# A change to a kernel

A Trainium2 kernel in raw Bass. Each change is traced through the code before it is run; then its result is given, and at the end why.

## The inputs

From the reference program:

~~~python
D_MODEL = 1024
BATCH = 1
SEQ = 128
DEPTH = 1
DEC_BATCH = 1
DEC_SEQ = 512
PAST_LEN = 128
GRID_W = 64
HEAD_DIM = 64
N_HEADS_A = D_MODEL // 2 // HEAD_DIM
N_KV_A = N_HEADS_A // 4
N_HEADS_B = D_MODEL // 2 // HEAD_DIM
N_KV_B = N_HEADS_B // 4
Q_A_W = N_HEADS_A * HEAD_DIM
KV_A_W = N_KV_A * HEAD_DIM
Q_B_W = N_HEADS_B * HEAD_DIM
KV_B_W = N_KV_B * HEAD_DIM
IN_W = Q_A_W + 2 * KV_A_W + Q_B_W + 2 * KV_B_W
MIX_W = Q_A_W + Q_B_W
BLOCK = 128
WINDOW = 128
ROPE_THETA = 10000.0
N_EXPERTS = 16
CAPACITY_FACTOR = 2
D_FF_EXPERT = D_MODEL
N_MOD = 6
EPS = 1e-6
NEG_INF = -1e30
kernel_name = 'hybrid_dit_prefix_gqa_swa_ec_moe_step'
_drawn_inputs = setup_inputs
def setup_inputs(seed: int = 0) -> dict:
    key = jax.random.key(seed)
    ks = jax.random.split(key, 24)
    f32 = jnp.float32
    def nrm(k, shape, scale=1.0):
        return jax.random.normal(k, shape, f32) * scale
    def gain(k, shape):
        return 1.0 + 0.05 * jax.random.normal(k, shape, f32)
    return {
        'x_prompt': nrm(ks[0], (BATCH, SEQ, D_MODEL)),
        'x_sample': nrm(ks[1], (DEC_BATCH, DEC_SEQ, D_MODEL)),
        'cache_a_k': nrm(ks[2], (DEC_BATCH, DEPTH, PAST_LEN, N_KV_A, HEAD_DIM)),
        'cache_a_v': nrm(ks[3], (DEC_BATCH, DEPTH, PAST_LEN, N_KV_A, HEAD_DIM)),
        'cache_b_k': nrm(ks[4], (DEC_BATCH, DEPTH, PAST_LEN, N_KV_B, HEAD_DIM)),
        'cache_b_v': nrm(ks[5], (DEC_BATCH, DEPTH, PAST_LEN, N_KV_B, HEAD_DIM)),
        'c': nrm(ks[6], (DEC_BATCH, D_MODEL)),
        'c_ctx': nrm(ks[7], (D_MODEL,)),
        'w_ada': nrm(ks[8], (DEPTH, D_MODEL, N_MOD * D_MODEL), 0.5 * D_MODEL ** -0.5),
        'b_ada': nrm(ks[9], (DEPTH, N_MOD * D_MODEL), 0.02),
        'g_pre_attn': gain(ks[10], (DEPTH, D_MODEL)),
        'w_in': nrm(ks[11], (DEPTH, D_MODEL, IN_W), D_MODEL ** -0.5),
        'g_qa': gain(ks[12], (DEPTH, HEAD_DIM)),
        'g_ka': gain(ks[13], (DEPTH, HEAD_DIM)),
        'sink_b': nrm(ks[14], (DEPTH, N_HEADS_B), 0.5),
        'w_out': nrm(ks[15], (DEPTH, MIX_W, D_MODEL), MIX_W ** -0.5),
        'g_post_attn': gain(ks[16], (DEPTH, D_MODEL)),
        'g_pre_ffn': gain(ks[17], (DEPTH, D_MODEL)),
        'w_router': nrm(ks[18], (DEPTH, D_MODEL, N_EXPERTS), D_MODEL ** -0.5),
        'w_gate': nrm(ks[19], (DEPTH, N_EXPERTS, D_MODEL, D_FF_EXPERT), D_MODEL ** -0.5),
        'w_up': nrm(ks[20], (DEPTH, N_EXPERTS, D_MODEL, D_FF_EXPERT), D_MODEL ** -0.5),
        'w_down': nrm(ks[21], (DEPTH, N_EXPERTS, D_FF_EXPERT, D_MODEL), D_FF_EXPERT ** -0.5),
        'g_post_ffn': gain(ks[22], (DEPTH, D_MODEL)),
    }
def setup_inputs(seed=0):
    import zlib
    import numpy as np
    out = dict(_drawn_inputs(seed))
    spreads = {}
    factors = {'g_qa': 3.173, 'sink_b': 8.0, 'g_post_ffn': 4.092}
    for name, (base, spread) in spreads.items():
        noise = np.random.default_rng([zlib.crc32(name.encode()), seed]).standard_normal(out[name].shape)
        drawn = base * np.exp(spread * noise) if base else spread * noise
        out[name] = jnp.asarray(drawn.astype(out[name].dtype))
    for name, factor in factors.items():
        out[name] = (out[name] * factor).astype(out[name].dtype)
    return out
~~~

## The kernel

This version passes the check below. Parts that the changes do not touch are left out, as marked.

~~~python
from contextlib import ExitStack
import numpy as np
import concourse.bass as bass
from concourse import mybir
F32 = mybir.dt.float32
F32R = mybir.dt.float32r
I32 = mybir.dt.int32
U32 = mybir.dt.uint32
ALU = mybir.AluOpType
ACT = mybir.ActivationFunctionType
AX = mybir.AxisListType
P = 128
D = 1024
KC = D // P
CTX = 128
LAT = 512
TILES = (CTX + LAT) // P
LT = LAT // P
TOK = CTX + LAT
DH = 64
HEADS = 8
PAIRS = HEADS // 2
E = 16
# ... lines 24 to 26 left out
HALF = D // 2
QUART = D // 4
N_MOD = 6
EPS = 1e-6
SLOTS = 6
UNIT = 4096
NEG = -1e30
CTX_ROWS = 4 * CTX + 4 * (CPAD - CAP_C)
UNITS = ([("ada", m, h) for m in (0, 1) for h in (0, 1)] + [("win", 0, 0), ("win", 1, 0)]
         + [("ada", m, h) for m in (2, 3) for h in (0, 1)] + [("ada", 4, 0), ("win", 2, 0)]
         + [("ada", 4, 1), ("ada", 5, 0), ("ada", 5, 1)] + [("wout", 0, h) for h in (0, 1)])
UNIT_SLOT = [1, 2, 3, 4, 5, 0, 2, 3, 4, 2, 3, 5, 4, 2, 3, 4, 5]
ADA_AFTER = {2: 2, 5: 3, 8: 4, 11: 5}
COLS = {0: 0, 1: 1, 3: 2, 4: 3}
OUT_ORDER = [1, 2, 3, 4, 0]
# ... lines 42 to 48 stand in the diff
    return max((v for v in range(u) if slot_of(v) == s), default=None)
KEY_AT = {-1: 2 * P, 0: 0, 1: P, 2: 3 * P, 3: 4 * P}
# ... lines 51 to 57 left out
def key_parts(g, t):
    if t == 0:
        return [(0, TOK, CTX)]
    first, n = KEY_AT[value_blocks(g, t)[0]], key_count(g, t)
# ... lines 62 to 64 left out
def build(nc, A, out):
    ctx = ExitStack()
    with ctx:
# ... lines 68 to 73 left out
        def sem(name):
            return ctx.enter_context(nc.semaphore(name))
# ... lines 76 to 78 left out
        ring = sb("ring", SLOTS * UNIT)
# ... lines 80 to 85 left out
        kt = sb("kt", 2 * 2 * (TOK + CTX))
# ... lines 87 to 89 left out
        ident = sb("ident", P)
        mod = sb("mod", N_MOD * QUART)
# ... lines 92 to 95 left out
        cvec = sb("cvec", 2 * KC)
# ... lines 97 to 106 left out
        x_in = reg1[:, :].rearrange("p (t d) -> p t d", t=TILES)
        hT = reg2.rearrange("p (c n) -> p c n", c=KC)
        attnT = reg1[:, :].rearrange("p (c n) -> p c n", c=KC)
        h2T = attnT
        xn = reg2.rearrange("p (t d) -> p t d", t=TILES)
        xr = reg3[:, :].rearrange("p (t d) -> p t d", t=TILES)
        total = xn
# ... lines 114 to 119 left out
        silu = reg3[:, 4352:4608].rearrange("p (c m) -> p c m", c=KC)
# ... lines 121 to 132 left out
        gate_rows = qt[:, 3072:3072 + 2 * D].rearrange("p (c n) -> p c n", c=2)
        cmod = colmod[:, :].rearrange("p (m c k) -> p m c k", m=4, c=2)
        modq = mod[:, :].rearrange("p (m n) -> p m n", m=N_MOD)
        ss1, ms1, rs1 = small[:, 0:5], small[:, 5:10], small[:, 10:15]
# ... lines 137 to 141 left out
        ssf, msf, rsf = small[:, 95:100], small[:, 100:105], small[:, 105:110]
# ... lines 143 to 150 left out
        row_l = kt[:, 1800:1800 + E + 2].bitcast(I32)
        row_c = kt[:, 1820:1820 + E + 2].bitcast(I32)
        g_l, g_c = kt[:, 1840:1840 + E], kt[:, 1856:1856 + E]
        get_l, get_c = kt[:, 1872:1873].bitcast(I32), kt[:, 1873:1874].bitcast(I32)
        put_l, put_c = kt[:, 1874:1875].bitcast(I32), kt[:, 1875:1876].bitcast(I32)
        xg_l, xg_c = reg1[:, 0:512], reg1[:, 512:768]
        xT_l = [v.rearrange("p (j h s) -> p j h s", j=4, h=2) for v in (reg1[:, 768:1280], kt[:, 2048:2560])]
        xT_c = [v.rearrange("p (j q s) -> p j q s", j=2, q=4) for v in (reg1[:, 1280:1536], kt[:, 2560:2816])]
        s_l, s_c = reg1[:, 1536:2048], reg1[:, 2048:2304]
        a_l, a_c = reg1[:, 2304:2816], reg1[:, 2816:3072]
# ... lines 161 to 167 stand in the diff
        ps = ctx.enter_context(nc.psum_tensor("ps", [P, 8, 512], F32))
        flat = ps[:, :, :].rearrange("p b n -> p (b n)")
# ... lines 170 to 174 left out
        def scores_of(u):
            g, h, t = HEAD_UNITS[u]
            n = key_count(g, t)
# ... lines 178 to 183 stand in the diff
            if k == 0 or s == 0:
                for g in (0, 1):
                    if k == 0:
                        src = cache[:, 2 * g * P:(2 * g + 1) * P]
                    elif t == 0:
                        src = kv_ctx[:, 256 * g:256 * g + P]
                    else:
                        src = rot[:, (k - 1) % 2, g * P:(g + 1) * P]
                    dst = split[:, b, 512 * g:512 * g + 512].rearrange("p (v r u d) -> p r v u d", v=2, r=2, u=2)
# ... lines 193 to 196 left out
        cond_in, early_in, consts_in = sem("cond_in"), sem("early_in"), sem("consts_in")
        x_loaded = [sem(f"x_loaded{t}") for t in range(TILES)]
# ... lines 199 to 202 left out
        silu_cleared, silu_ready = sem("silu_cleared"), sem("silu_ready")
        x_squared, x_mean, x_rstd, x_normed = sem("x_squared"), sem("x_mean"), sem("x_rstd"), sem("x_normed")
# ... lines 205 to 210 stand in the diff
        scores_done, negmax_ready, exp_done = sem("scores_done"), sem("negmax_ready"), sem("exp_done")
        sink_exp, probs_ready = sem("sink_exp"), sem("probs_ready")
# ... lines 213 to 227 left out
        put_copied, added_l, added_c = sem("put_copied"), sem("added_l"), sem("added_c")
        xe_turned, xe_scaled, xe_ready = sem("xe_turned"), sem("xe_scaled"), sem("xe_ready")
        gate_a, gate_b, up_a, up_b, down_a, down_b = (sem(n) for n in (
            "gate_a", "gate_b", "up_a", "up_b", "down_a", "down_b"))
        up_c, silu_done = sem("up_c"), sem("silu_done")
        act_l_ready, act_l_turned = sem("act_l_ready"), sem("act_l_turned")
        act_c_ready, act_c_turned = sem("act_c_ready"), sem("act_c_turned")
# ... lines 235 to 241 stand in the diff
        N_CONSTS = 17
        LOADS = [sum((2 if UNITS[v][:2] == ("win", 0) else 1) for v in range(len(UNITS)) if slot_of(v) == s)
# ... lines 244 to 246 left out
        def _(sp):
            sp.dma_start(cvec[:, :], A["c_columns"]).then_inc(cond_in, 16)
# ... lines 249 to 261 left out
            for u, (kind, m, h) in enumerate(UNITS):
                dst = ring_slot(slot_of(u))
# ... lines 264 to 270 stand in the diff
                if kind == "ada":
                    src = A["w_ada"][0].rearrange("(p c) n -> p c n", c=KC)[:, 4 * h:4 * h + 4, m * D:(m + 1) * D]
                    sp.dma_start(dst.rearrange("p (c n) -> p c n", c=4), src).then_inc(slot_in[slot_of(u)], 16)
                elif kind == "win":
                    w = A["w_in"][0].rearrange("(c p) n -> p c n", p=P)
                    d = dst.rearrange("p (c n) -> p c n", c=KC)
                    if m == 0:
                        sp.dma_start(d[:, :, 0:256], w[:, :, 512:768]).then_inc(slot_in[slot_of(u)], 16)
                        sp.dma_start(d[:, :, 256:512], w[:, :, 1280:1536]).then_inc(slot_in[slot_of(u)], 16)
                    else:
                        first = 0 if m == 1 else 768
                        sp.dma_start(d, w[:, :, first:first + 512]).then_inc(slot_in[slot_of(u)], 16)
                else:
                    src = A["w_out"][0].rearrange("(c p) n -> p c n", p=P)[:, 4 * h:4 * h + 4, :]
                    sp.dma_start(dst.rearrange("p (c n) -> p c n", c=4), src).then_inc(slot_in[slot_of(u)], 16)
            sp.wait_ge(qkT_ready, 3 * TILES + 1)
            sp.wait_ge(ada_done, N_MOD)
            sp.dma_start(masks, A["window_masks"].rearrange("a p j -> p a j")).then_inc(masks_in, 16)
            for t in range(TILES):
                src = A["x_prompt"][0] if t == 0 else A["x_sample"][0, (t - 1) * P:t * P]
                sp.dma_start(xr[:, t, :], src).then_inc(x_again, 16)
            def expert_weight(e, kind, half, s):
                w = (A["w_gate"], A["w_up"], A["w_down"])[kind]
                src = w[0].rearrange("e (c p) n -> e p c n", p=P)[e][:, 4 * half:4 * half + 4, :]
                sp.dma_start(ring_slot(s).rearrange("p (c n) -> p c n", c=4), src).then_inc(slot_in[s], 16)
            for s in range(SLOTS):
                sp.wait_ge(*freed[unit_before(len(UNITS), s)])
                if s == 0:
                    sp.wait_ge(pv_done, len(HEAD_UNITS) // 2)
                expert_weight(0, s // 2, s % 2, s)
            sp.wait_ge(scores_done, len(HEAD_UNITS))
            sp.wait_ge(rows_stored, 16 * TILES)
            sp.wait_ge(xn_turned, 2 * TILES)
            for half in (0, 1):
                expert_weight(1, 0, half, SLOTS + half)
            def refill(e, kind, odd=False):
                used = ((gate_a, gate_b), (up_a, up_b), (down_a, down_b))[kind]
                for half in (0, 1):
                    sp.wait_ge(used[half], e - 1 if kind == 0 else e)
                    expert_weight(e, kind, half, SLOTS + half if odd else 2 * kind + half)
            refill(2, 0)
            with sp.Fori(0, E // 2 - 2) as pair:
                for odd in (0, 1):
                    refill(pair * 2 + odd + 1, 1)
                    refill(pair * 2 + odd + 3, 0, odd=not odd)
                    refill(pair * 2 + odd + 1, 2)
            for e in range(E - 3, E):
                refill(e, 1)
# ... lines 319 to 330 stand in the diff
                loads = sum((2 if UNITS[v][:2] == ("win", 0) else 1) for v in range(u + 1) if slot_of(v) == slot_of(u))
                pe.wait_ge(slot_in[slot_of(u)], 16 * loads)
            def unit_at(u, c):
                return ring_slot(slot_of(u)).rearrange("p (c n) -> p c n", c=c)
            ada_units = [u for u, x in enumerate(UNITS) if x[0] == "ada"]
            win_units = [u for u, x in enumerate(UNITS) if x[0] == "win"]
            wout_units = [u for u, x in enumerate(UNITS) if x[0] == "wout"]
            def ada(m):
                if m:
                    pe.wait_ge(mod_ready, m)
                for h in (0, 1):
                    u = ada_units[2 * m + h]
                    landed(u)
                    w = unit_at(u, 4)
                    for c in range(4):
                        for q in range(4):
                            last = pe.matmul(ps[32 * q:32 * q + 32, 4, 0:QUART], silu[:, 4 * h + c, :],
                                             w[:, c, q * QUART:(q + 1) * QUART],
                                             start=(h == 0 and c == 0), stop=(h == 1 and c == 3))
                    last.then_inc(ada_done if h else ada_half, 1)
            def mod_columns(n, m):
                pe.wait_ge(mod_ready, m + 1)
                if n:
                    pe.wait_ge(modcol_ready, n)
# ... lines 355 to 376 stand in the diff
                s, t = divmod(i, TILES)
                if i == 1:
                    pe.wait_ge(ht_ready, KC)
# ... lines 380 to 382 left out
                    pe.wait_ge(nat_ready, i - 1)
# ... lines 384 to 391 stand in the diff
                last.then_inc(proj_done, 1)
            def turned_banks(k):
                return (2, 3) if k % 2 == 0 else (5, 6)
            def turn_qk(k):
                pe.wait_ge(split_ready, k + 1)
                if k < 2:
                    pe.wait_ge(htc_ready, KC)
# ... lines 399 to 562 left out
            pe.transpose(ps[0:E, 1, 0:P], expl[:, 0, :], ident[:, :]).then_inc(aff_turned, 1)
# ... lines 564 to 569 left out
            G, U, GC, Y, YC, TX, TC, TA = (ps[:, b, :] for b in range(8))
            def turn_rows(n):
                pe.wait_ge(gathered_l, n * 16 + 16)
                pe.wait_ge(gathered_c, n * 16 + 16)
                for j in range(4):
                    pe.transpose(TX[:, j * P:(j + 1) * P], xg_l[:, j * P:(j + 1) * P], ident[:, :])
                for j in range(2):
                    last = pe.transpose(TC[:, j * P:(j + 1) * P], xg_c[:, j * P:(j + 1) * P], ident[:, :])
                last.then_inc(xe_turned, 1)
            def weight_in(s, e):
                pe.wait_ge(slot_in[s], e * 16 + 16 * (LOADS[s] + 1))
            def gate_in(half, pair, odd):
                if odd:
                    pe.wait_ge(slot_in[SLOTS + half], pair * 16 + 16)
                else:
                    pe.wait_ge(slot_in[half], pair * 16 + 16 * (LOADS[half] + 1))
            def product_l(s, o, x):
                w = ring_slot(s).rearrange("p (c n) -> p c n", c=4)
# ... lines 588 to 595 stand in the diff
                hf = s % 2
                for j in range(4):
                    c = 4 * hf + j
                    for q in range(4):
                        last = pe.matmul(o[32 * q:32 * q + 32, :], x[:, c % 2, c // 2, :],
                                         w[:, j, q * QUART:(q + 1) * QUART], start=(c == 0), stop=(c == KC - 1))
                return last
            pe.wait_ge(rows_ready, 1)
            pe.wait_ge(gate_ready, 8)
            turn_rows(0)
            def gate_product(pair, odd, half):
                gate_in(half, pair, odd)
# ... lines 608 to 619 stand in the diff
                pe.wait_ge(act_c_ready, e + 1)
                if following:
                    pe.wait_ge(xe_ready, e + 2)
                    gate_product(*following, 0)
                for j in range(2):
                    last = pe.transpose(TC[:, QUART + j * P:QUART + (j + 1) * P], a_c[:, j * P:(j + 1) * P],
                                        ident[:, :])
                last.then_inc(act_c_turned, 1)
                pe.wait_ge(act_l_ready, e + 1)
                for j in range(4):
                    last = pe.transpose(TA[:, j * P:(j + 1) * P], a_l[:, j * P:(j + 1) * P], ident[:, :])
                last.then_inc(act_l_turned, 1)
                if following:
                    gate_product(*following, 1)
                pe.wait_ge(y_ready, e + 1)
# ... lines 635 to 640 stand in the diff
                product_c(5, YC[:, 0:QUART], aT_c)
                product_l(5, Y, aT_l).then_inc(down_b, 1)
            pe.wait_ge(xe_ready, 1)
            gate_product(0, 0, 0)
            gate_product(0, 0, 1)
            with pe.Fori(0, E // 2 - 1) as pair:
# ... lines 647 to 653 stand in the diff
            def load(dst, src, **how):
                act.dma_start(dst, src, **how).then_inc(consts_in, 16)
                n_loads[0] += 1
# ... lines 657 to 665 stand in the diff
            load(cache[:, 3 * P:4 * P], A["cache_b_v"][0, 0].rearrange("t h d -> t (h d)"))
            load(gqk[:, 0:DH], A["g_qa"].to_broadcast([P, DH]))
            load(gqk[:, DH:2 * DH], A["g_ka"].to_broadcast([P, DH]))
            load(rope[:, :, :, :].rearrange("p a t d -> p (a t) d"),
                 A["rope_tables"].rearrange("a (t p) d -> p (a t) d", p=P))
            load(sink[:, :], A["sink_b"].to_broadcast([P, HEADS]))
            load(wr[:, :].rearrange("p (c e) -> p c e", e=E), A["w_router"][0].rearrange("(c p) e -> p c e", p=P))
            for n, name in enumerate(("g_post_attn", "g_post_ffn")):
                rows = A[name].rearrange("a (q n) -> q a n", q=4)
# ... lines 675 to 693 stand in the diff
                    act.wait_ge(consts_in, 16 * N_CONSTS)
                else:
# ... lines 696 to 698 left out
                for src, dst in part_sources(k):
                    last = act.activation(dst[:, 0].bitcast(F32R), src, ACT.Copy)
                last.then_inc(high_ready, 1)
            def first_half_out(k):
# ... lines 703 to 705 left out
                if k == 0 or s == 0:
                    at = KEY_AT[-1] if k == 0 else (TOK if t == 0 else KEY_AT[t - 1])
                    dst = kT[0][:, :, at:at + P]
                else:
                    if k == TILES + 1:
                        act.wait_ge(added_l, 16)
                        act.wait_ge(added_c, 16)
                        act.wait_ge(pad_cleared, 16)
                    dst = qT[s - 1][:, 0:4, t * P:(t + 1) * P]
                act.activation(dst, bank, ACT.Copy).then_inc(qkT_act, 1)
            for i in range(3 * TILES):
                s, t = divmod(i, TILES)
                act.wait_ge(proj_done, i + 1)
                if s == 0 and t == 0:
                    dst = kv_ctx[:, :]
                else:
                    dst = nat[:, i % 2, :]
                    if i >= 2:
                        act.wait_ge(rot_ready, i - 1)
                if s < 2:
# ... lines 726 to 728 left out
                    act.activation(sq[:, 0:n], ps[:, i % 2, 0:n], ACT.Square).then_inc(sq_ready, 1)
                act.activation(dst, ps[:, i % 2, :], ACT.Copy).then_inc(nat_ready, 1)
# ... lines 731 to 739 left out
            def exponentials(u):
# ... lines 741 to 748 left out
                dst = probs[:, u % 3, 0:n]
                if g == 0 and t:
                    dst = dst.rearrange("p (b n) -> p b n", b=2)
                act.activation(dst, scores_of(u), ACT.Exp, bias=negm[:, b:b + 1],
                               scale=DH ** -0.5, accum_out=den[:, b:b + 1]).then_inc(exp_done, 1)
# ... lines 754 to 810 left out
            for half in (0, 1):
                act.wait_ge(xn_turned, 2 * TILES - 1 + half)
                for c in range(4):
                    k = 4 * half + c
                    last = act.activation(h2T[:, k, 0:P], out_at(4)[:, half, c * P:(c + 1) * P], ACT.Identity,
                                          bias=cmod[:, 2, 0, k:k + 1], scale=cmod[:, 3, 0, k:k + 1])
# ... lines 817 to 821 left out
            def silu_gate(e):
                act.wait_ge(gate_b, e + 1)
                act.activation(s_c, ps[:, 2, 0:QUART], ACT.Silu).then_inc(silu_done, 1)
                act.activation(s_l, ps[:, 0, :], ACT.Silu).then_inc(silu_done, 1)
            def copy_turned(e):
                act.wait_ge(act_c_turned, e + 1)
                act.activation(aT_c.rearrange("p j q s -> p (j q s)"), ps[:, 6, QUART:], ACT.Copy).then_inc(actT_c_ready, 1)
                act.wait_ge(act_l_turned, e + 1)
                act.activation(aT_l.rearrange("p j h s -> p (j h s)"), ps[:, 7, :], ACT.Copy).then_inc(actT_l_ready, 1)
            silu_gate(0)
            with act.Fori(0, E - 1) as e:
# ... lines 833 to 847 stand in the diff
            def link(ins):
# ... lines 849 to 859 stand in the diff
                n = COLS[m]
                dve.wait_ge(modcol_done, n + 1)
                for cond in (0, 1):
                    dst = cmod[:, n, cond, :].rearrange("p (q j) -> p q j", j=2)
                    if n % 2 == 0:
                        last = dve.tensor_copy(dst, cols[:, :, :, cond])
# ... lines 866 to 870 left out
            dve.tensor_tensor(modq[:, 0, :], ps[:, 4, 0:QUART], modq[:, 0, :], ALU.add).then_inc(mod_ready, 1)
            columns(0)
            dve.wait_ge(ada_done, 2)
            dve.tensor_tensor(modq[:, 1, :], ps[:, 4, 0:QUART], modq[:, 1, :], ALU.add).then_inc(mod_ready, 1)
# ... lines 875 to 882 stand in the diff
            gq = gqk[:, 0:DH]
            gq_swap = gq.rearrange("p (a b d) -> p a b d", a=2, b=2)
            for t in range(LT):
                dve.tensor_tensor(ropeq[:, 0, t, :], rope[:, 0, t, :], gq, ALU.mult)
# ... lines 887 to 910 left out
            def qk_out(k):
# ... lines 912 to 914 left out
                if k == 0 or s == 0:
                    at = KEY_AT[-1] if k == 0 else (TOK if t == 0 else KEY_AT[t - 1])
                    dst = kT[1][:, :, at:at + P]
                else:
                    if k == TILES + 1:
                        dve.wait_ge(added_l, 16)
                        dve.wait_ge(added_c, 16)
                        dve.wait_ge(pad_cleared, 16)
                    dst = qT[s - 1][:, 4:8, t * P:(t + 1) * P]
                dve.tensor_copy(dst, bank).then_inc(qkT_ready, 1)
            for i in range(3 * TILES):
# ... lines 926 to 932 left out
                src = kv_ctx[:, :] if i == 0 else nat[:, i % 2, :]
# ... lines 934 to 1131 left out
            dve.tensor_copy(g_l, turned[:, 1, :]).then_inc(y_ready, 1)
            dve.tensor_copy(row_c[:, 0:E], turned[:, 2, :])
            dve.tensor_copy(g_c, turned[:, 3, :]).then_inc(rows_ready, 1)
            def modulate(n, odd):
                dve.wait_ge(xe_turned, n + 1)
                tx = ps[:, 5, :].rearrange("p (j h s) -> p j h s", j=4, h=2)
                tc = ps[:, 6, 0:QUART].rearrange("p (j q s) -> p j q s", j=2, q=4)
                by_l = [cmod[:, m, 1, :].rearrange("p (h j) -> p j h", h=2).unsqueeze(3).to_broadcast([P, 4, 2, CAP_L])
                        for m in (2, 3)]
                by_c = [cmod[:, m, 0, :].rearrange("p (q j) -> p j q", q=4).unsqueeze(3).to_broadcast([P, 2, 4, CPAD])
                        for m in (2, 3)]
                dve.tensor_tensor(xT_l[odd], tx, by_l[1], ALU.mult)
                dve.tensor_tensor(xT_c[odd], tc, by_c[1], ALU.mult).then_inc(xe_scaled, 1)
                dve.wait_ge(xe_scaled, n + 1)
                dve.tensor_tensor(xT_l[odd], xT_l[odd], by_l[0], ALU.add)
                dve.tensor_tensor(xT_c[odd], xT_c[odd], by_c[0], ALU.add).then_inc(xe_ready, 1)
            def activations(e):
                dve.wait_ge(up_c, e + 1)
                dve.wait_ge(silu_done, e * 2 + 2)
                dve.tensor_tensor(a_c, s_c, ps[:, 2, QUART:], ALU.mult).then_inc(act_c_ready, 1)
                dve.wait_ge(up_b, e + 1)
                dve.tensor_tensor(a_l, s_l, ps[:, 1, :], ALU.mult).then_inc(act_l_ready, 1)
            def weigh(e):
                dve.wait_ge(down_b, e + 1)
                dve.wait_ge(added_l, e * 16 + 16)
                dve.wait_ge(added_c, e * 16 + 16)
# ... lines 1158 to 1187 stand in the diff
            pool.wait_ge(mhalf_set, 1)
            def root(dst, mean, n, ready, done, count):
                pool.wait_ge(ready, count)
                pool.tensor_tensor(dst, mean, mhalf[:, 0:n], ALU.pow).then_inc(done, 1)
            for t in range(TILES):
                root(rs1[:, t:t + 1], ms1[:, t:t + 1], 1, x_mean, x_rstd, t + 1)
            pool.wait_ge(proj_done, 1)
            pool.wait_ge(zeros_set, 1)
            pool.dma_start(sum_l.rearrange("(p a) (b n) -> p (a b) n", p=P, n=QUART),
                           zeros.unsqueeze(1).to_broadcast([P, 16, QUART])).then_inc(added_l, 16)
            pool.dma_start(sum_c.rearrange("(p a) n -> p a n", p=64),
                           zeros[0:64].unsqueeze(1).to_broadcast([64, CTX_ROWS // 64, QUART])).then_inc(added_c, 16)
            pool.dma_start(rows_c[4 * CTX:CTX_ROWS], zeros[0:CTX_ROWS - 4 * CTX]).then_inc(pad_cleared, 16)
# ... lines 1201 to 1207 left out
            pool.iota(lists[:, 2, :].rearrange("e (q r) -> e q r", q=4)[:, :, CAP_C:], [[CPAD - CAP_C, 4], [1, CPAD - CAP_C]],
                      base=4 * CTX, channel_multiplier=0, allow_small_or_imprecise_dtypes=True).then_inc(pad_set, 1)
            pool.memset(lists[:, 3, :].rearrange("e (q r) -> e q r", q=4)[:, :, CAP_C:], 0.0).then_inc(pad_set, 1)
            pool.memset(kt[:, 1800:1840].bitcast(I32), 0).then_inc(pad_set, 1)
            def hold(pool):
                pool.tensor_tensor(held, mhalf[:, 0:1], mhalf[:, 1:2], ALU.add).then_inc(held_ops, 1)
            def gather(n):
                pool.tensor_copy(get_l, row_l[:, bass.ds(n, 1)])
                pool.tensor_copy(get_c, row_c[:, bass.ds(n, 1)]).then_inc(get_copied, 1)
                pool.wait_ge(get_copied, n + 1)
                hold(pool)
                pool.indirect_dma_start(xg_l, None, rows_l, bass.IndirectOffsetOnAxis(ap=get_l, axis=0))\
                    .then_inc(gathered_l, 16)
                pool.indirect_dma_start(xg_c, None, rows_c, bass.IndirectOffsetOnAxis(ap=get_c, axis=0))\
                    .then_inc(gathered_c, 16)
            pool.wait_ge(rows_ready, 1)
            pool.wait_ge(rows_stored, 16 * TILES)
            pool.wait_ge(pad_cleared, 16)
# ... lines 1226 to 1234 stand in the diff
                pool.tensor_copy(put_c, row_c[:, bass.ds(e, 1)]).then_inc(put_copied, 1)
                pool.wait_ge(put_copied, e + 1)
                pool.wait_ge(y_ready, e + 2)
                hold(pool)
                pool.indirect_dma_start(sum_l, bass.IndirectOffsetOnAxis(ap=put_l, axis=0), y_l, None,
# ... lines 1240 to 1253 stand in the diff
_OUTS = [(1, CTX, D), (1, LAT, D)] + [(1, 1, CTX, 2, DH)] * 4
GRID_W = 64
# ... lines 1256 to 1290 left out
~~~

## The check

Each version is built for the chip and then run in the instruction-level simulator with its race detector on. The run must end, and the outputs must be finite and agree with the reference within bounds. A version can fail by a data race, a semaphore race, a deadlock, NaN or inf, wrong values, a read of memory that it has not written, or a refusal by the build. The simulator fills memory that was never written with NaN and refuses most reads of bytes that still belong to an earlier tile.

## Change 1, to the kernel above

~~~diff
--- before.py
+++ after.py
@@ -42,7 +42,8 @@
 HEAD_UNITS = ([(0, h, t) for t in range(TILES) for h in range(HEADS)]
               + [(1, h, t) for t in OUT_ORDER for h in range(HEADS)])
 A_UNITS = TILES * HEADS
-POOL_GATED = (0, 2)
+SUM_BANKS = {0: (0, 6, 1), 1: (5, 7, 1), 2: (0, 2, 1), 3: (2, 8, 5), 4: (3, 5, 1)}
+SUMMED_BY_PE = (2, 3, 4)
 def slot_of(u):
     return UNIT_SLOT[u]
 def unit_before(u, s):
@@ -161,7 +162,11 @@
         aT_l = reg1[:, 3072:3584].rearrange("p (j h s) -> p j h s", j=4, h=2)
         aT_c = reg1[:, 3584:3840].rearrange("p (j q s) -> p j q s", j=2, q=4)
         y_l, y_c = reg1[:, 3840:4352], reg1[:, 4352:4608]
-        squares = x_in
+        squares = ring[:, 0:D]
+        number_l, number_c = ring[:, D:D + LAT], ring[:, D + LAT:D + TOK]
+        put_on_l, put_on_c = ring[:, UNIT:UNIT + LAT], ring[:, UNIT + LAT:UNIT + TOK]
+        last_row_l, last_row_c = kt[:, 1880:1881], kt[:, 1881:1882]
+        gated = ring[:, 2 * UNIT:2 * UNIT + TILES * D].rearrange("p (t d) -> p t d", t=TILES)
         zeros = qt[:, 0:QUART]
         rows_l, rows_c = dram("rows_l", [2 * LAT, HALF]), dram("rows_c", [CTX_ROWS, QUART])
         sum_l, sum_c = dram("sum_l", [2 * LAT, HALF]), dram("sum_c", [CTX_ROWS, QUART])
@@ -178,6 +183,9 @@
             if g == 0 and t:
                 return two[u % 2].rearrange("p (b n) -> p b n", b=2)[:, :, 0:n // 2]
             return scores_at(u)[:, 0:n]
+        def sums_at(t):
+            first, end, step = SUM_BANKS[t]
+            return ps[:, first:end:step, :]
         def part_sources(k):
             b = k % 2
             s, t = divmod(k - 1, TILES)
@@ -205,6 +213,7 @@
         ada_half, ada_done, mod_ready = sem("ada_half"), sem("ada_done"), sem("mod_ready")
         modcol_done, modcol_ready = sem("modcol_done"), sem("modcol_ready")
         xt_done, ht_ready, htc_ready = sem("xt_done"), sem("ht_ready"), sem("htc_ready")
+        ht_raw, htc_raw, bias_cleared = sem("ht_raw"), sem("htc_raw"), sem("bias_cleared")
         proj_done, nat_ready, sq_ready = sem("proj_done"), sem("nat_ready"), sem("sq_ready")
         head_mean, head_rstd, rot_ready = sem("head_mean"), sem("head_rstd"), sem("rot_ready")
         qk_turned, qkT_ready, qkT_act = sem("qk_turned"), sem("qkT_ready"), sem("qkT_act")
@@ -235,7 +244,9 @@
         actT_l_ready, actT_c_ready, y_ready = sem("actT_l_ready"), sem("actT_c_ready"), sem("y_ready")
         sum_in = [sem(f"sum_in{t}") for t in range(TILES)]
         f_squared, f_mean, f_rstd = sem("f_squared"), sem("f_mean"), sem("f_rstd")
-        f_gated, f_gated_pool, f_ready = sem("f_gated"), sem("f_gated_pool"), sem("f_ready")
+        numbered, last_rows, put_on_ready = sem("numbered"), sem("last_rows"), sem("put_on_ready")
+        down_c, y_copied_l, y_copied_c = sem("down_c"), sem("y_copied_l"), sem("y_copied_c")
+        put_on, f_added, f_gated, f_ready = sem("put_on"), sem("f_added"), sem("f_gated"), sem("f_ready")
         stored = sem("stored")
         dve_step, held_ops = sem("dve_step"), sem("held_ops")
         N_EARLY = 6
@@ -264,7 +275,7 @@
                 before = unit_before(u, slot_of(u))
                 if before is not None:
                     sp.wait_ge(*freed[before])
-                if u == 2:
+                if u == 0:
                     for t in range(TILES):
                         src = A["x_prompt"][0] if t == 0 else A["x_sample"][0, (t - 1) * P:t * P]
                         sp.dma_start(x_in[:, t, :], src).then_inc(x_loaded[t], 16)
@@ -319,12 +330,18 @@
                 if e + 2 < E:
                     refill(e + 2, 0, odd=True)
                 refill(e, 2)
-            sp.wait_ge(added_l, 16 * (E + 1))
-            sp.wait_ge(added_c, 16 * (E + 1))
+            sp.wait_ge(added_l, 16 * E)
+            sp.wait_ge(added_c, 16 * E)
+            sp.wait_ge(gate_b, E)
             for t in range(TILES):
                 src = (sum_c[0:4 * CTX].rearrange("(p q) n -> p (q n)", q=4) if t == 0 else
                        sum_l[2 * (t - 1) * P:2 * t * P].rearrange("(p q) n -> p (q n)", q=2))
                 sp.dma_start(total[:, t, :], src).then_inc(sum_in[t], 16)
+            for t in range(TILES):
+                sp.wait_ge(f_ready, t + 1)
+                dst = out[0][0] if t == 0 else out[1][0, (t - 1) * P:t * P]
+                sp.dma_start(dst, gated[:, t, :]).then_inc(stored, 16)
+            sp.wait_ge(stored, 16 * (4 + TILES))
         @block.tensor
         def _(pe):
             def landed(u):
@@ -355,22 +372,22 @@
                 for j in range(2):
                     last = pe.transpose(ps[:, 7, j * P:(j + 1) * P], modq[:, m, j * P:(j + 1) * P], ident[:, :])
                 last.then_inc(modcol_done, 1)
-            pe.wait_ge(silu_ready, 1)
-            ada(0)
             pe.wait_ge(early_in, 16 * N_EARLY)
-            mod_columns(0, 0)
             def turn_x(c):
                 if c >= 2:
-                    pe.wait_ge(ht_ready, c - 1)
-                    pe.wait_ge(htc_ready, c - 1)
+                    pe.wait_ge(ht_raw, c - 1)
+                    pe.wait_ge(htc_raw, c - 1)
                 for t in range(TILES):
                     if c == 0:
                         pe.wait_ge(x_normed, t + 1)
                     o = ps[:, 5 + c % 2, 0:P] if t == 0 else ps[:, 2 + c % 2, (t - 1) * P:t * P]
                     last = pe.transpose(o, x_in[:, t, c * P:(c + 1) * P], ident[:, :])
                 last.then_inc(xt_done, 1)
-            turn_x(0)
-            turn_x(1)
+            for c in range(KC):
+                turn_x(c)
+            pe.wait_ge(silu_ready, 1)
+            ada(0)
+            mod_columns(0, 0)
             ada(1)
             mod_columns(1, 1)
             def project(i):
@@ -384,8 +401,6 @@
                 w = unit_at(win_units[s], KC)
                 for c in range(KC):
                     if i == 0:
-                        if c + 2 < KC:
-                            turn_x(c + 2)
                         pe.wait_ge(htc_ready, c + 1)
                     last = pe.matmul(ps[:, i % 2, :], hT[:, c, t * P:(t + 1) * P], w[:, c, :],
                                      start=(c == 0), stop=(c == KC - 1))
@@ -588,8 +603,10 @@
                 hf = s % 2
                 for j in range(4):
                     for n in (0, 1):
-                        last = pe.matmul(o[64 * n:64 * n + 64, :], x[:, j, hf, :], w[:, j, n * HALF:(n + 1) * HALF],
-                                         start=(hf == 0 and j == 0), stop=(hf == 1 and j == 3))
+                        for r in (0, 32):
+                            last = pe.matmul(o[64 * n + r:64 * n + r + 32, :], x[:, j, hf, r:r + 32],
+                                             w[:, j, n * HALF:(n + 1) * HALF],
+                                             start=(hf == 0 and j == 0), stop=(hf == 1 and j == 3))
                 return last
             def product_c(s, o, x):
                 w = ring_slot(s).rearrange("p (c n) -> p c n", c=4)
@@ -608,12 +625,13 @@
                 s = SLOTS * odd + half
                 product_c(s, GC[:, 0:QUART], xT_c[odd])
                 product_l(s, G, xT_l[odd]).then_inc((gate_a, gate_b)[half], 1)
-            def expert(e, odd, following):
+            def expert(e, odd, following, final=False):
                 weight_in(2, e)
                 pe.wait_ge(silu_done, e * 2 + 2)
                 product_c(2, GC[:, QUART:], xT_c[odd])
                 product_l(2, U, xT_l[odd]).then_inc(up_a, 1)
-                turn_rows(e + 1)
+                if not final:
+                    turn_rows(e + 1)
                 weight_in(3, e)
                 product_c(3, GC[:, QUART:], xT_c[odd]).then_inc(up_c, 1)
                 product_l(3, U, xT_l[odd]).then_inc(up_b, 1)
@@ -635,6 +653,13 @@
                 weight_in(4, e)
                 pe.wait_ge(actT_c_ready, e + 1)
                 product_c(4, YC[:, 0:QUART], aT_c)
+                if final:
+                    weight_in(5, e)
+                    product_c(5, YC[:, 0:QUART], aT_c).then_inc(down_c, 1)
+                    pe.wait_ge(actT_l_ready, e + 1)
+                    product_l(4, Y, aT_l).then_inc(down_a, 1)
+                    product_l(5, Y, aT_l).then_inc(down_b, 1)
+                    return
                 pe.wait_ge(actT_l_ready, e + 1)
                 product_l(4, Y, aT_l).then_inc(down_a, 1)
                 weight_in(5, e)
@@ -647,7 +672,33 @@
                 expert(pair * 2, 0, (pair, 1))
                 expert(pair * 2 + 1, 1, (pair + 1, 0))
             expert(E - 2, 0, (E // 2 - 1, 1))
-            expert(E - 1, 1, None)
+            expert(E - 1, 1, None, final=True)
+            def total_onto(t, n):
+                pe.wait_ge(sum_in[t], 16)
+                pe.matmul(sums_at(t)[:, n, :], ident[:, :], total[:, t, n * HALF:(n + 1) * HALF], start=True, stop=False)
+            def last_onto(t):
+                for n in (0, 1):
+                    last = pe.matmul(sums_at(t)[:, n, :], put_on_l[64 * n:64 * n + 64, (t - 1) * P:t * P],
+                                     y_l[64 * n:64 * n + 64, :], start=t not in SUMMED_BY_PE, stop=True)
+                last.then_inc(put_on, 1)
+            pe.wait_ge(put_on_ready, 1)
+            pe.wait_ge(y_copied_c, 1)
+            pe.wait_ge(silu_done, 2 * E)
+            pe.wait_ge(actT_l_ready, E)
+            for q in range(4):
+                last = pe.matmul(ps[:, (0, 1, 2, 5)[q], 0:QUART], put_on_c[32 * q:32 * q + 32, :],
+                                 y_c[32 * q:32 * q + 32, :], start=True, stop=True)
+            last.then_inc(put_on, 1)
+            pe.wait_ge(f_added, 1)
+            total_onto(2, 0)
+            pe.wait_ge(y_copied_l, 2)
+            last_onto(1)
+            total_onto(2, 1)
+            last_onto(2)
+            for t in (3, 4):
+                total_onto(t, 0)
+                total_onto(t, 1)
+                last_onto(t)
         @block.scalar
         def _(act):
             n_loads = [0]
@@ -657,9 +708,22 @@
             act.dma_start(ident[:, :], A["identity"]).then_inc(early_in, 16)
             act.dma_start(gpre[:, :], A["g_pre_columns"]).then_inc(early_in, 16)
             b_rows = A["b_ada"][0].rearrange("(m q n) -> q m n", m=N_MOD, q=4)
+            act.wait_ge(bias_cleared, 1)
             for q in range(4):
-                act.dma_start(modq[32 * q:32 * q + 32, :, :], b_rows[q:q + 1].to_broadcast([32, N_MOD, QUART]))\
+                act.dma_start(modq[32 * q:32 * q + 2, :, :], b_rows[q:q + 1].to_broadcast([2, N_MOD, QUART]))\
                     .then_inc(early_in, 16)
+            act.wait_ge(cond_in, 16)
+            act.wait_ge(silu_cleared, 1)
+            act.activation(silu[:, :, 0:2], cvec[:, :].rearrange("p (c k) -> p k c", c=2), ACT.Silu).then_inc(silu_ready, 1)
+            for t in range(TILES):
+                act.wait_ge(x_loaded[t], 16)
+                act.activation(xn[:, t, :], x_in[:, t, :], ACT.Square, accum_out=ss1[:, t:t + 1]).then_inc(x_squared, 1)
+            for t in range(TILES):
+                act.wait_ge(x_rstd, t + 1)
+                act.activation(x_in[:, t, :], x_in[:, t, :], ACT.Identity, scale=rs1[:, t:t + 1]).then_inc(x_normed, 1)
+            for c in range(KC):
+                act.wait_ge(xt_done, c + 1)
+                act.activation(hT[:, c, 0:P], ps[:, 5 + c % 2, 0:P], ACT.Copy).then_inc(htc_raw, 1)
             load(cache[:, 0:P], A["cache_a_k"][0, 0].rearrange("t h d -> t (h d)"))
             load(cache[:, P:2 * P], A["cache_a_v"][0, 0].rearrange("t h d -> t (h d)"))
             load(cache[:, 2 * P:3 * P], A["cache_b_k"][0, 0].rearrange("t h d -> t (h d)"))
@@ -675,19 +739,10 @@
                 for q in range(4):
                     load(gpost[32 * q:32 * q + 32, n * QUART:(n + 1) * QUART], rows[q].to_broadcast([32, QUART]))
             assert n_loads[0] == N_CONSTS
-            act.wait_ge(cond_in, 16)
-            act.wait_ge(silu_cleared, 1)
-            act.activation(silu[:, :, 0:2], cvec[:, :].rearrange("p (c k) -> p k c", c=2), ACT.Silu).then_inc(silu_ready, 1)
-            for t in range(TILES):
-                act.wait_ge(x_loaded[t], 16)
-                act.activation(xn[:, t, :], x_in[:, t, :], ACT.Square, accum_out=ss1[:, t:t + 1]).then_inc(x_squared, 1)
-            for t in range(TILES):
-                act.wait_ge(x_rstd, t + 1)
-                act.activation(x_in[:, t, :], x_in[:, t, :], ACT.Identity, scale=rs1[:, t:t + 1]).then_inc(x_normed, 1)
             act.wait_ge(modcol_ready, 2)
             for c in range(KC):
-                act.wait_ge(xt_done, c + 1)
-                act.activation(hT[:, c, 0:P], ps[:, 5 + c % 2, 0:P], ACT.Identity, bias=cmod[:, 0, 0, c:c + 1],
+                act.wait_ge(htc_raw, c + 1)
+                act.activation(hT[:, c, 0:P], hT[:, c, 0:P], ACT.Identity, bias=cmod[:, 0, 0, c:c + 1],
                                scale=cmod[:, 1, 0, c:c + 1]).then_inc(htc_ready, 1)
             def high_part(k):
                 if k == 0:
@@ -833,15 +888,24 @@
                 copy_turned(e)
                 silu_gate(e + 1)
             copy_turned(E - 1)
-            for t in range(TILES):
-                act.wait_ge(sum_in[t], 16)
-                act.activation(squares[:, t, :], total[:, t, :], ACT.Square,
+            act.wait_ge(added_l, 16 * E)
+            act.wait_ge(added_c, 16 * E)
+            act.wait_ge(down_c, 1)
+            act.activation(y_c, ps[:, 4, 0:QUART], ACT.Copy).then_inc(y_copied_c, 1)
+            def square_sum(t):
+                if t in SUMMED_BY_PE:
+                    act.wait_ge(put_on, t + 1)
+                    src = sums_at(t)
+                else:
+                    act.wait_ge(f_added, t + 1)
+                    src = total[:, t, :].rearrange("p (a n) -> p a n", a=2)
+                act.activation(squares.rearrange("p (a n) -> p a n", a=2), src, ACT.Square, scale=1.0 / 32.0,
                                accum_out=ssf[:, t:t + 1]).then_inc(f_squared, 1)
-            for t in range(TILES):
-                act.wait_ge(f_ready, t + 1)
-                dst = out[0][0] if t == 0 else out[1][0, (t - 1) * P:t * P]
-                act.dma_start(dst, total[:, t, :]).then_inc(stored, 16)
-            act.wait_ge(stored, 16 * (4 + TILES))
+            square_sum(0)
+            act.wait_ge(down_b, E)
+            act.activation(y_l[:, 0:QUART], ps[:, 3, 0:QUART], ACT.Copy).then_inc(y_copied_l, 1)
+            for t in range(1, TILES):
+                square_sum(t)
         @block.vector
         def _(dve):
             chain = [0]
@@ -849,11 +913,15 @@
                 ins.then_inc(dve_step, 1)
                 chain[0] += 1
                 dve.wait_ge(dve_step, chain[0])
+            dve.memset(mod[:, :], 0.0).then_inc(bias_cleared, 1)
             dve.memset(mhalf[:, :], -0.5).then_inc(mhalf_set, 1)
             dve.memset(silu.rearrange("p c m -> p (c m)"), 0.0).then_inc(silu_cleared, 1)
             for t in range(TILES):
                 dve.wait_ge(x_squared, t + 1)
                 dve.tensor_scalar(ms1[:, t:t + 1], ss1[:, t:t + 1], 1.0 / D, EPS, ALU.mult, ALU.add).then_inc(x_mean, 1)
+            for c in range(KC):
+                dve.wait_ge(xt_done, c + 1)
+                dve.tensor_copy(hT[:, c, P:TOK], ps[:, 2 + c % 2, :]).then_inc(ht_raw, 1)
             dve.wait_ge(early_in, 16 * N_EARLY)
             cols = ps[:, 7, 0:2 * P].rearrange("p (j q r) -> p q j r", j=2, q=4)
             def columns(m):
@@ -875,8 +943,8 @@
             columns(1)
             dve.wait_ge(modcol_ready, 2)
             for c in range(KC):
-                dve.wait_ge(xt_done, c + 1)
-                dve.tensor_scalar(hT[:, c, P:TOK], ps[:, 2 + c % 2, :], cmod[:, 1, 1, c:c + 1], cmod[:, 0, 1, c:c + 1],
+                dve.wait_ge(ht_raw, c + 1)
+                dve.tensor_scalar(hT[:, c, P:TOK], hT[:, c, P:TOK], cmod[:, 1, 1, c:c + 1], cmod[:, 0, 1, c:c + 1],
                                   ALU.mult, ALU.add).then_inc(ht_ready, 1)
             dve.wait_ge(consts_in, 16 * N_CONSTS)
             link(dve.tensor_scalar(nsink[:, :], sink[:, :], -1.0, None, ALU.mult))
@@ -1158,30 +1226,61 @@
                 dve.tensor_scalar(y_l, ps[:, 3, :], g_l[:, bass.ds(e, 1)], None, ALU.mult)
                 dve.tensor_scalar(y_c, ps[:, 4, 0:QUART], g_c[:, bass.ds(e, 1)], None, ALU.mult).then_inc(y_ready, 1)
             modulate(0, 0)
-            with dve.Fori(0, E // 2) as pair:
+            with dve.Fori(0, E // 2 - 1) as pair:
                 for odd in (0, 1):
                     modulate(pair * 2 + odd + 1, 1 - odd)
                     activations(pair * 2 + odd)
                     weigh(pair * 2 + odd)
-            def last_gated(t):
-                dve.wait_ge(f_squared, t + 1)
-                dve.tensor_scalar(msf[:, t:t + 1], ssf[:, t:t + 1], 1.0 / D, EPS, ALU.mult, ALU.add).then_inc(f_mean, 1)
-                if t not in POOL_GATED:
-                    dve.tensor_tensor(total[:, t, :], total[:, t, :], gate_rows[:, min(t, 1), :], ALU.mult).then_inc(f_gated, 1)
-            def last_sum(t):
+            modulate(E - 1, 1)
+            activations(E - 2)
+            weigh(E - 2)
+            dve.tensor_copy(last_row_l, row_l[:, E - 1:E])
+            dve.tensor_copy(last_row_c, row_c[:, E - 1:E]).then_inc(last_rows, 1)
+            dve.wait_ge(last_rows, 1)
+            dve.wait_ge(numbered, 6)
+            dve.wait_ge(gate_b, E)
+            dve.tensor_scalar(put_on_l, number_l, last_row_l, g_l[:, E - 1:E], ALU.is_equal, ALU.mult)
+            dve.tensor_scalar(put_on_c, number_c, last_row_c, g_c[:, E - 1:E], ALU.is_equal, ALU.mult)\
+                .then_inc(put_on_ready, 1)
+            activations(E - 1)
+            def gate_sum(t):
+                if t in SUMMED_BY_PE:
+                    dve.wait_ge(put_on, t + 1)
+                    src = sums_at(t)
+                else:
+                    src = total[:, t, :].rearrange("p (a n) -> p a n", a=2)
+                dve.tensor_tensor(gated[:, t, :].rearrange("p (a n) -> p a n", a=2), src,
+                                  gate_rows[:, min(t, 1), :].rearrange("p (a n) -> p a n", a=2), ALU.mult)\
+                    .then_inc(f_gated, 1)
+            def add_x1(t):
                 dve.wait_ge(f_rstd, t + 1)
-                if t in POOL_GATED:
-                    dve.wait_ge(f_gated_pool, POOL_GATED.index(t) + 1)
-                else:
-                    dve.wait_ge(f_gated, sum(v not in POOL_GATED for v in range(t + 1)))
-                dve.scalar_tensor_tensor(total[:, t, :], total[:, t, :], rsf[:, t:t + 1], xr[:, t, :],
+                dve.wait_ge(f_gated, t + 1)
+                dve.scalar_tensor_tensor(gated[:, t, :], gated[:, t, :], rsf[:, t:t + 1], xr[:, t, :],
                                          ALU.mult, ALU.add).then_inc(f_ready, 1)
-            for t in range(TILES):
-                last_gated(t)
-                if t >= 2:
-                    last_sum(t - 2)
-            last_sum(TILES - 2)
-            last_sum(TILES - 1)
+            dve.wait_ge(up_b, E)
+            dve.wait_ge(sum_in[0], 16)
+            dve.wait_ge(put_on, 1)
+            quarters = total[:, 0, :].rearrange("p (q n) -> p q n", q=4)
+            dve.tensor_tensor(quarters[:, 0:3], quarters[:, 0:3], ps[:, 0:3, 0:QUART], ALU.add)
+            dve.tensor_tensor(quarters[:, 3], quarters[:, 3], ps[:, 5, 0:QUART], ALU.add).then_inc(f_added, 1)
+            dve.wait_ge(f_added, 1)
+            gate_sum(0)
+            add_x1(0)
+            dve.wait_ge(down_b, E)
+            dve.tensor_copy(y_l[:, QUART:], ps[:, 3, QUART:]).then_inc(y_copied_l, 1)
+            dve.wait_ge(sum_in[1], 16)
+            dve.wait_ge(put_on, 2)
+            halves = total[:, 1, :].rearrange("p (a n) -> p a n", a=2)
+            dve.tensor_tensor(halves, halves, sums_at(1), ALU.add).then_inc(f_added, 1)
+            dve.wait_ge(f_added, 2)
+            gate_sum(1)
+            gate_sum(2)
+            add_x1(1)
+            gate_sum(3)
+            add_x1(2)
+            gate_sum(4)
+            add_x1(3)
+            add_x1(4)
         @block.gpsimd
         def _(pool):
             pool.memset(zeros, 0.0).then_inc(zeros_set, 1)
@@ -1226,9 +1325,7 @@
             gather(0)
             pool.wait_ge(xe_turned, 1)
             gather(1)
-            with pool.Fori(0, E) as e:
-                pool.wait_ge(xe_turned, e + 2)
-                gather(e + 2)
+            def scatter(e):
                 pool.wait_ge(added_l, e * 16 + 16)
                 pool.wait_ge(added_c, e * 16 + 16)
                 pool.tensor_copy(put_l, row_l[:, bass.ds(e, 1)])
@@ -1240,14 +1337,24 @@
                                         compute_op=ALU.add).then_inc(added_l, 16)
                 pool.indirect_dma_start(sum_c, bass.IndirectOffsetOnAxis(ap=put_c, axis=0), y_c, None,
                                         compute_op=ALU.add).then_inc(added_c, 16)
-            pool.wait_ge(added_l, 16 * (E + 1))
-            pool.wait_ge(added_c, 16 * (E + 1))
+            with pool.Fori(0, E - 2) as e:
+                pool.wait_ge(xe_turned, e + 2)
+                gather(e + 2)
+                scatter(e)
+            scatter(E - 2)
+            pool.wait_ge(gate_b, E - 1)
+            pool.wait_ge(held_ops, 2 * E - 1)
+            for h in (0, 1):
+                pool.iota(number_l[64 * h:64 * h + 64, :], [[2, LAT]], base=h, channel_multiplier=0,
+                          allow_small_or_imprecise_dtypes=True).then_inc(numbered, 1)
+            for q in range(4):
+                pool.wait_ge(numbered, 2 + q)
+                pool.iota(number_c[32 * q:32 * q + 32, :], [[4, CTX]], base=q, channel_multiplier=0,
+                          allow_small_or_imprecise_dtypes=True).then_inc(numbered, 1)
             for t in range(TILES):
+                pool.wait_ge(f_squared, t + 1)
+                pool.tensor_scalar(msf[:, t:t + 1], ssf[:, t:t + 1], EPS, None, ALU.add).then_inc(f_mean, 1)
                 root(rsf[:, t:t + 1], msf[:, t:t + 1], 1, f_mean, f_rstd, t + 1)
-                if t in POOL_GATED:
-                    pool.wait_ge(f_squared, t + 1)
-                    pool.tensor_tensor(total[:, t, :], total[:, t, :], gate_rows[:, min(t, 1), :], ALU.mult)\
-                        .then_inc(f_gated_pool, 1)
 _INS = ["x_prompt", "x_sample", "cache_a_k", "cache_a_v", "cache_b_k", "cache_b_v", "w_ada", "b_ada",
         "w_in", "g_qa", "g_ka", "sink_b", "w_out", "g_post_attn", "w_router", "w_gate",
         "w_up", "w_down", "g_post_ffn"]
~~~

### Trace

1. Hunks in order.
- Constants: `SUM_BANKS`, `SUMMED_BY_PE`; `POOL_GATED` goes.
- Views: `squares`, `number_*`, `put_on_*`, `gated` in `ring`; `last_row_*` at `kt` column 1880/1881; `sums_at`.
- New semaphores for raw hT and for the last expert.
- SP: x loads move to `u == 0`; final waits become `16 * E` plus `gate_b`; output stores move here from ACT.
- PE: all eight `turn_x` before `ada(0)`; `product_l` split into 32-row outputs; `final` expert; a tail in banks 0-7.
- ACT: bias DMAs to 2 rows per quadrant after a memset; silu, squares, norms and raw copies ahead of the constant loads; new tail.
- DVE: raw copies, then in-place modulation; loop one pair shorter; new tail.
- Pool: `scatter` split out, iotas, mean in the root loop.

2. Front end: can it stall? PE `turn_x(c)` waits `ht_raw, c - 1` and `htc_raw, c - 1`. DVE and ACT give those after `xt_done, c + 1`. For c=2 it needs 1 and 1, produced from xt_done=1; for c=7 it needs 6, produced from xt_done=6. `x_normed` needs Pool's `x_rstd`, which needs DVE's `x_mean`, placed before DVE's raw loop. ACT's wait on `bias_cleared` is met by DVE's first instruction. `early_in` totals ident, gpre and 4 bias rows = 6 = `N_EARLY`. No cycle.

3. Are hT bytes safe over xn? Both are `reg2`. The Square dump of tile t precedes `x_squared`, then x_rstd, then `x_normed`; c=0 of `turn_x` waits for all five. DVE and ACT write hT only after xt_done, so the dumps are finished. The in-place pass waits `ht_raw, c + 1` or `htc_raw, c + 1`, a completion count of its own engine, so the same-engine read after write that the Trainium skill's VectorE page warns about is covered. Banks 2/3 are free for `turn_qk`, since `mod_ready` 1 comes from DVE after its raw loop and PE waits for it in `mod_columns(0, 0)`.

4. Rows 2-31 of each mod quadrant now hold zero rather than bias. Silu columns 2 onward are zero, so those rows never held a condition. `columns` reads `cols[:, :, :, cond]` with cond 0 and 1, which do receive bias. The builder of `gate_rows` is left out. Constants: 4 cache + 2 gqk + rope + sink + wr + 8 gpost = 17, unchanged.

5. `product_l`: output rows 64n+r to +32, stationary `x[:, j, hf, r:r + 32]`, four quadrants of one bank. Each start clears only its own quadrant, and each quadrant holds one group from c=0 to c=7. Values are the same.

6. Expert counts. Pool gathers 0, 1, then e+2 for e=0..13, ending at 15. `turn_rows(15)` runs in expert 14; expert 15 skips it. DVE's loop ends with modulate(14,0), activations(13), weigh(13); then modulate(15,1), activations(14), weigh(14). `xe_ready` reaches 16, as expert 14 wants. `y_ready` is 1+15=16, which is what expert 15 and scatter(14) wait for. `added_l` is 16 + 15*16 = 256 = `16 * E`. `held_ops` is 16 gathers + 15 scatters = 31 = `2 * E - 1`. All agree.

7. Reused ring bytes. `number_*` and `squares` lie in slot 0 (0:1664), `put_on_*` in slot 1. Their last weights are gate 14, because odd gates go to slots 6 and 7. Pool waits `gate_b, E - 1`, DVE `gate_b, E`, and ACT passed gate_b 16 in `silu_gate`. `gated` covers 8192:13312, slot 2 and part of 3; its writer follows `dve.wait_ge(up_b, E)`. `total` is loaded after `gate_b, E`, and the last scatter has landed. Closed by those waits.

8. Does the selection arithmetic hold? number_l = 2i+h on partitions 64h..; y_l's partition 64n+s carries half n, and sum_l is read as `(p q) n` with q=2. number_c = 4i+q on 32q... Padding rows start at 512, above the maximum 511, so they select nothing. `tensor_scalar` takes two fp32 [P,1] scalars (last_row converted from int32, then g). The copies are waited through `last_rows`, the iotas through `numbered, 6`. Matmul `put_on_l[64n:64n+64, 128 tokens]` against y_l [64,512] gives [128,512], one bank.

9. PE tail banks. `put_on_c` writes 0,1,2,5: bank 0 and GC were read before silu_done 32, U and GC before act_l/act_c_ready 16, TX before xe_ready 16. Row tiles go to four different banks. DVE adds them and raises f_added to 1, before `total_onto(2, 0)` restarts bank 0. Tile 1 uses 5,6: 6 was emptied by ACT before actT_c_ready, 5 by f_added. Tile 3 uses 2 and 7 (`2:8:5`); 7 is covered by `actT_l_ready, E`. Tile 4 uses 3,4, after y_copied_l 2 and y_copied_c. The accumulation starts with ident times total, start=True, then last_onto with start=False: sound.

10. y buffers: y_c and y_l are still scatter(14)'s source until added reaches 256. ACT waits for both counts. DVE's half of y_l comes after `put_on, 1`, which follows y_copied_c, which follows ACT's waits. Ordered.

11. Same-bank reads by two engines: ACT copies `ps[:, 3, 0:QUART]` and DVE `ps[:, 3, QUART:]`, both after `down_b, E`. What orders them? DVE comes after add_x1(0), hence after square_sum(0), but ACT's copy also comes after square_sum(0); neither waits for the other. Likewise `square_sum(t)` and `gate_sum(t)` for t=2,3,4 both wait only `put_on, t + 1` and read the same banks. The Trainium skill's PSUM page states that ScalarE-read with VectorE-read of one bank × quadrant collides on hardware, so on silicon this is a real exposure. No bytes change between the reads, so it is no read/write race; whether the simulator's detector counts two readers as a bank conflict cannot be settled from the lines. This remains open.

12. Tail stall? DVE add_x1(0) needs f_rstd 1, from Pool's f_mean, from f_squared 1, from f_added 1, already raised. y_copied_l reaches 2 from one ACT and one DVE copy. PE then raises put_on 2..5; DVE goes gate_sum(1), gate_sum(2), add_x1(1) and so on; ACT squares in tile order. f_gated rises 1..5 in order. SP stores follow f_ready; stored is 16*9. No cycle.

13. Numbers: Square with scale 1/32 sums to sum/1024, the mean; Pool adds EPS and raises to -0.5. `squares` is overwritten by successive ACT instructions and never read. Each DVE operation on PSUM has one PSUM input. Legal.

14. Weighing. Counts, banks, ring reuse and the row selection close. The riskiest access is the unordered pair of readers of bank 3, with the same pattern in tiles 2-4; against a simulator looking for conflicting accesses, read with read changes nothing, and every write to those banks is fenced by y_copied_l, y_copied_c, f_added or put_on. A pass is the more likely outcome; the remaining doubt is a bank conflict.

Verdict before the run: it passes the check (chance of passing: 68 in 100).

### Result

The version failed with a data race.

~~~text
PsumBankConflict: PSUM bank conflict (core 0): DVE READ(ps) and the earlier Activation READ(ps) both use PSUM bank 3, partitions 0-31, and nothing orders them: the earlier instruction is Activation instruction #422 and engine DVE is only synchronized with Activation instructions through #421.
Prior Instruction I-4018 : ACT Activation wait:S[down_b]>=16 out=[dt.float32@reg1_set+3840:[[5120, 128], [1, 256]]] in=[dt.float32@ps_set+1536:[[4096, 128], [1, 256]], 0, 1, 0] func=ActivationFunctionType.Copy  update:S[y_copied_l]++1
Current Instruction I-5622 : DVE TensorCopy wait:S[down_b]>=16 out=[dt.float32@reg1_set+4096:[[5120, 128], [1, 256]]] in=[dt.float32@ps_set+1792:[[4096, 128], [1, 256]]]  update:S[y_copied_l]++1
~~~

## Trying a fix

Step 11 found this fault: Activation's `y_copied_l` copy (I-4018) and DVE's `tensor_copy` (I-5622) read bank 3 after the same `down_b` count. Missing is an order from ACT to DVE; `gate_sum` needs it for tiles 2-4 too, since `square_sum` precedes `f_rstd` anyway.

~~~diff
--- before.py
+++ after.py
@@ -1247,4 +1247,5 @@
                 if t in SUMMED_BY_PE:
                     dve.wait_ge(put_on, t + 1)
+                    dve.wait_ge(f_squared, t + 1)
                     src = sums_at(t)
                 else:
@@ -1268,4 +1269,5 @@
             add_x1(0)
             dve.wait_ge(down_b, E)
+            dve.wait_ge(y_copied_l, 1)
             dve.tensor_copy(y_l[:, QUART:], ps[:, 3, QUART:]).then_inc(y_copied_l, 1)
             dve.wait_ge(sum_in[1], 16)
~~~

Before DVE's own increment only ACT can raise `y_copied_l` to 1, so bank 3 is read in turn; PE still sees 2. `f_squared` at `t + 1` puts each `gate_sum` on PSUM behind its `square_sum`, which waits only for `put_on` and earlier DVE work, so no cycle arises. The unrun tail remains a risk: repeated writes of `squares`, and accumulation from 64-row operands onto `total`. A pass is likely. Chance of passing: 80 in 100.

The patched version failed with a data race.

~~~text
RaceCondition: Single-core race (core 0)
WRITE(ring) without proper synchronization with prior op WRITE(ring) which is Activation instruction #423, but this WRITE is only synchronized with Activation instructions through #422.
Prior Instruction I-4020 : ACT Activation wait:S[f_added]>=2 out=[dt.float32@ring_set:[[24576, 128], [1, 1024]], dt.float32@small_set+96:[[160, 128], [1, 1]]] in=[dt.float32@reg2_qt_set+1024:[[10240, 128], [1, 1024]], 0, 0.03125, 0] func=ActivationFunctionType.Square  update:S[f_squared]++1
Current Instruction I-4022 : ACT Activation wait:S[put_on]>=3 out=[dt.float32@ring_set:[[24576, 128], [1, 1024]], dt.float32@small_set+97:[[160, 128], [1, 1]]] in=[dt.float32@ps_set:[[4096, 128], [1, 1024]], 0, 0.03125, 0] func=ActivationFunctionType.Square  update:S[f_squared]++1
~~~

### A second try, on top of the first

The first cause was right and the bank conflict is gone; a fault it hid now shows. Activation's I-4020 is `square_sum(1)` (`f_added` 2, `small` column 96) and I-4022 is `square_sum(2)` (`put_on` 3, column 97). Both write the same 1024 columns of `ring`, the `squares` dump, and ACT is synchronized only through #422, not with #423. Change 1 shrank `squares` from five tiles of `x_in` to one, so every tile overwrites the last. `square_sum(1)` was ordered behind `square_sum(0)` through DVE's `f_rstd` wait and `f_added` 2; `put_on` 3 to 5 carry no such tie, so tiles 3 and 4 have the slip too. A repair must make each square wait for the completion of the one before; `f_squared` at `t` counts that, with no extra space.

~~~diff
--- before.py
+++ after.py
@@ -906,4 +906,5 @@
             act.activation(y_l[:, 0:QUART], ps[:, 3, 0:QUART], ACT.Copy).then_inc(y_copied_l, 1)
             for t in range(1, TILES):
+                act.wait_ge(f_squared, t)
                 square_sum(t)
         @block.vector
~~~

Only ACT raises `f_squared`, once per tile in order, so the count `t` means that tiles 0 to `t - 1` have finished writing `squares` before tile `t` starts. The wait looks only at earlier ACT work, so it closes no cycle and changes no count. The `ssf` columns and the tiles of `gated` are distinct. Among what remains unrun are PE's accumulation for tiles 3 and 4 and the final comparison of values. Chance of passing: 88 in 100.

The patched version passed the check.

The pass confirms the order of the `squares` writes together with the two waits of the first try; it was not run on a chip. The patch cures the write fault and keeps the whole change. It gives up the overlap of one square with the next, as the first try gave up DVE's reading of a sum beside ACT. No run tested the `f_squared` wait in `gate_sum` alone, so its need is not proven by a run; it rests on both engines reading the same banks, not on `f_rstd`, for which only `add_x1` waits. The second try's "must" is too strong: a dump of its own for each tile would also remove the write fault. The squares of tiles 3 and 4, and all that waits for them, were unrun then too.

## Why change 1 failed

The rule comes from the message and the PSUM page alike: two engines on one bank × quadrant need an order, reads against reads included. Before the change DVE alone read bank 3 in `weigh`, and the closing sums lay in SBUF.

The second rule comes from the second message: two writes of the same SBUF bytes need an order given by waits, direct or through other engines, also on one engine, where an explicit drain between them serves too, and also where nothing reads the bytes. Before the change `squares` was `x_in`, with one tile for each `t`.

A chip would be harmed by the first fault whenever the reads overlap: the Trainium skill's PSUM page measured ScalarE-read against VectorE-read, disjoint columns too, raising `PSUM_COLLISION` and mostly returning wrong data. For the second fault the printed lines show no harm to an output, since nothing in them reads `squares`; there the last patch is shown only to satisfy the check.

The trace in hindsight. Step 11 found the exact pair, the missing wait and the page's rule, and also the second pair in tiles 2 to 4. It then left the matter open: "whether the simulator's detector counts two readers as a bank conflict cannot be settled from the lines". Step 14 resolved it the wrong way with "read with read changes nothing". That assumed a PSUM conflict needs a write. The check as printed does not name a PSUM bank conflict, but the page cited in step 11 counts reads against reads, so the printed material gave that assumption no support and pointed towards a failure. Step 14's remark that every write is fenced is beside the point, because that fault lies between two readers.

Step 13 saw the second fault's lines, "`squares` is overwritten by successive ACT instructions and never read", and ended with "Legal". That nothing reads the bytes does not order the writes, and the patched version needed a wait there. Step 14's "the remaining doubt is a bank conflict" is false for the same reason. The counts recomputed in steps 6 and 12, among them `added_l` 256, `held_ops` 31 and `stored` at 16 times 9, agree with the code; four of the increments of `stored` stand on left-out lines.

To carry over. When a change splits the evacuation of one PSUM bank × quadrant between ScalarE and VectorE, or lets both read the same sum, look for an order by waits, direct or through other engines, from one reader to the other. A shared wait on the matmul orders neither, and disjoint columns do not help. When it shrinks a scratch buffer to one tile, look for such an order, or on one engine an explicit drain, between its successive writes, even on one engine.
